# A change to a kernel

A Trainium2 kernel in Tile for eight cores. Each change is traced through the code before it is run; then its result is given, and at the end why.

## The reference

~~~python
import math
import jax, jax.numpy as jnp
from jax import lax
import numpy as np
D_MODEL = 1024
BATCH = 1
SEQ = 512
DEPTH = 1
DEC_BATCH = 1
DEC_SEQ = 1024
PAST_LEN = 128
HEAD_DIM = 64
N_Q_HEADS = 8
N_KV_HEADS = 2
GROUP = N_Q_HEADS // N_KV_HEADS
ATTN_W = N_Q_HEADS * HEAD_DIM
KV_W = N_KV_HEADS * HEAD_DIM
POOL_WINDOWS = (2, 4, 8, 16)
POOL_CH = 128
POOL_W = POOL_CH * len(POOL_WINDOWS)
MIX_W = ATTN_W + POOL_W
IN_W = ATTN_W + 2 * KV_W + POOL_W
D_FF = 4 * D_MODEL
PLE_DIM = 256
GRID_W = 64
ROPE_THETA = 10000.0
ROPE_PAIRS = HEAD_DIM // 4
Q_BLOCK = 128
EPS = 1e-6
kernel_name = "hybrid_gqa_pool_encoder"
def _rmsnorm(x, g):
    xf = x.astype(jnp.float32)
    y = xf * lax.rsqrt(jnp.mean(xf * xf, axis=-1, keepdims=True) + EPS)
    return (y * g.astype(jnp.float32)).astype(x.dtype)
def _grid_angles(T):
    rows = T // GRID_W
    row = jnp.repeat(jnp.arange(rows, dtype=jnp.float32), GRID_W)
    col = jnp.tile(jnp.arange(GRID_W, dtype=jnp.float32), rows)
    inv_freq = ROPE_THETA ** (-jnp.arange(ROPE_PAIRS, dtype=jnp.float32) / ROPE_PAIRS)
    return row[:, None] * inv_freq[None, :], col[:, None] * inv_freq[None, :]
def _rope_half(x, ang):
    x1, x2 = x[..., :ROPE_PAIRS], x[..., ROPE_PAIRS:]
    c = jnp.cos(ang)[None, :, None, :]
    s = jnp.sin(ang)[None, :, None, :]
    return jnp.concatenate([x1 * c - x2 * s, x2 * c + x1 * s], axis=-1)
def _axial_rope(x, ang_row, ang_col):
    xf = x.astype(jnp.float32)
    half = HEAD_DIM // 2
    y = jnp.concatenate([_rope_half(xf[..., :half], ang_row),
                         _rope_half(xf[..., half:], ang_col)], axis=-1)
    return y.astype(x.dtype)
def _attention(q, k, v, q_g, k_g):
    B, T = q.shape[0], q.shape[1]
    ang_row, ang_col = _grid_angles(T)
    q = _axial_rope(_rmsnorm(q, q_g), ang_row, ang_col)
    k = _axial_rope(_rmsnorm(k, k_g), ang_row, ang_col)
    scale = 1.0 / math.sqrt(HEAD_DIM)
    nb = T // Q_BLOCK
    qb = q.reshape(B, nb, Q_BLOCK, N_KV_HEADS, GROUP, HEAD_DIM).transpose(1, 0, 2, 3, 4, 5)
    def block(qi):
        s = jnp.einsum('bqkgd,bskd->bkgqs', qi, k).astype(jnp.float32) * scale
        p = jax.nn.softmax(s, axis=-1).astype(v.dtype)
        return jnp.einsum('bkgqs,bskd->bqkgd', p, v)
    o = lax.map(block, qb)
    return o.transpose(1, 0, 2, 3, 4, 5).reshape(B, T, ATTN_W)
def _pool_mixer(u, w_pool, pool_scale):
    B, T, C = u.shape
    uf = u.astype(jnp.float32)
    cs = jnp.concatenate([jnp.zeros((B, 1, C), jnp.float32), jnp.cumsum(uf, axis=1)], axis=1)
    t = jnp.arange(T)
    outs = []
    for g, w in enumerate(POOL_WINDOWS):
        half = w // 2
        lo = jnp.clip(t - half, 0, T)
        hi = jnp.clip(t + half, 0, T)
        csg = cs[:, :, g * POOL_CH:(g + 1) * POOL_CH]
        win_sum = jnp.take(csg, hi, axis=1) - jnp.take(csg, lo, axis=1)
        mean = win_sum / (hi - lo).astype(jnp.float32)[None, :, None]
        outs.append(mean - uf[:, :, g * POOL_CH:(g + 1) * POOL_CH])
    d = jnp.stack(outs, axis=2).astype(u.dtype)
    y = jnp.einsum('btgc,gcd->btgd', d, w_pool).reshape(B, T, C)
    return y * pool_scale
def _layer(h, p_i, norm_mix_g, w_in, q_norm_g, k_norm_g, w_pool, pool_scale, w_out,
           norm_mlp_g, w_up, w_down, norm_ple_g, w_ple_gate, w_ple_proj):
    B, T, _ = h.shape
    a = _rmsnorm(h, norm_mix_g)
    z = a @ w_in
    q = z[..., :ATTN_W].reshape(B, T, N_Q_HEADS, HEAD_DIM)
    k = z[..., ATTN_W:ATTN_W + KV_W].reshape(B, T, N_KV_HEADS, HEAD_DIM)
    v = z[..., ATTN_W + KV_W:ATTN_W + 2 * KV_W].reshape(B, T, N_KV_HEADS, HEAD_DIM)
    u = z[..., ATTN_W + 2 * KV_W:]
    o_attn = _attention(q, k, v, q_norm_g, k_norm_g)
    o_pool = _pool_mixer(u, w_pool, pool_scale)
    h = h + jnp.concatenate([o_attn, o_pool], axis=-1) @ w_out
    m = _rmsnorm(h, norm_mlp_g)
    h = h + jnp.square(jax.nn.relu(m @ w_up)) @ w_down
    gate = jax.nn.sigmoid((_rmsnorm(h, norm_ple_g) @ w_ple_gate).astype(jnp.float32)).astype(h.dtype)
    h = h + gate * (p_i @ w_ple_proj)
    return h
def _trunk(x, p, norm_mix_g, w_in, q_norm_g, k_norm_g, w_pool, pool_scale, w_out,
           norm_mlp_g, w_up, w_down, norm_ple_g, w_ple_gate, w_ple_proj, final_norm_g):
    h = x
    for i in range(DEPTH):
        h = _layer(h, p[i], norm_mix_g[i], w_in[i], q_norm_g[i], k_norm_g[i], w_pool[i],
                   pool_scale[i], w_out[i], norm_mlp_g[i], w_up[i], w_down[i],
                   norm_ple_g[i], w_ple_gate[i], w_ple_proj[i])
    return _rmsnorm(h, final_norm_g)
def setup_float32(seed: int = 0) -> dict:
    key = jax.random.key(0)
    ks = jax.random.split(key, 20)
    f32 = jnp.float32
    def nrm(k, shape, scale):
        return jax.random.normal(k, shape, f32) * scale
    def gain(k, shape):
        return 1.0 + 0.05 * jax.random.normal(k, shape, f32)
    return {
        "x_prompt": nrm(ks[0], (BATCH, SEQ, D_MODEL), 1.0),
        "x_sample": nrm(ks[1], (DEC_BATCH, DEC_SEQ, D_MODEL), 1.0),
        "p_prompt": nrm(ks[2], (DEPTH, BATCH, SEQ, PLE_DIM), 1.0),
        "p_sample": nrm(ks[3], (DEPTH, DEC_BATCH, DEC_SEQ, PLE_DIM), 1.0),
        "norm_mix_g": gain(ks[4], (DEPTH, D_MODEL)),
        "w_in": nrm(ks[5], (DEPTH, D_MODEL, IN_W), D_MODEL ** -0.5),
        "q_norm_g": gain(ks[6], (DEPTH, HEAD_DIM)),
        "k_norm_g": gain(ks[7], (DEPTH, HEAD_DIM)),
        "w_pool": nrm(ks[8], (DEPTH, len(POOL_WINDOWS), POOL_CH, POOL_CH), POOL_CH ** -0.5),
        "pool_scale": gain(ks[9], (DEPTH, POOL_W)),
        "w_out": nrm(ks[10], (DEPTH, MIX_W, D_MODEL), MIX_W ** -0.5),
        "norm_mlp_g": gain(ks[11], (DEPTH, D_MODEL)),
        "w_up": nrm(ks[12], (DEPTH, D_MODEL, D_FF), D_MODEL ** -0.5),
        "w_down": nrm(ks[13], (DEPTH, D_FF, D_MODEL), D_FF ** -0.5),
        "norm_ple_g": gain(ks[14], (DEPTH, D_MODEL)),
        "w_ple_gate": nrm(ks[15], (DEPTH, D_MODEL, D_MODEL), D_MODEL ** -0.5),
        "w_ple_proj": nrm(ks[16], (DEPTH, PLE_DIM, D_MODEL), PLE_DIM ** -0.5),
        "final_norm_g": gain(ks[17], (D_MODEL,)),
    }
def reference_float32(x_prompt, x_sample, p_prompt, p_sample, norm_mix_g, w_in, q_norm_g, k_norm_g,
              w_pool, pool_scale, w_out, norm_mlp_g, w_up, w_down, norm_ple_g, w_ple_gate,
              w_ple_proj, final_norm_g):
    y_prompt = _trunk(x_prompt, p_prompt, norm_mix_g, w_in, q_norm_g, k_norm_g, w_pool, pool_scale,
                      w_out, norm_mlp_g, w_up, w_down, norm_ple_g, w_ple_gate, w_ple_proj, final_norm_g)
    y_sample = _trunk(x_sample, p_sample, norm_mix_g, w_in, q_norm_g, k_norm_g, w_pool, pool_scale,
                      w_out, norm_mlp_g, w_up, w_down, norm_ple_g, w_ple_gate, w_ple_proj, final_norm_g)
    return (y_prompt, y_sample)
_drawn_inputs = setup_float32
def setup_float32(seed=0):
    import zlib
    import numpy as np
    out = dict(_drawn_inputs(seed))
    spreads = {}
    factors = {'q_norm_g': 8.0, 'k_norm_g': 8.0, 'norm_ple_g': 24.969}
    for name, (base, spread) in spreads.items():
        noise = np.random.default_rng([zlib.crc32(name.encode()), seed]).standard_normal(out[name].shape)
        drawn = base * np.exp(spread * noise) if base else spread * noise
        out[name] = __import__('jax').numpy.asarray(drawn.astype(out[name].dtype))
    for name, factor in factors.items():
        out[name] = (out[name] * factor).astype(out[name].dtype)
    return out
def setup_inputs():
    return {k: jnp.asarray(v).astype(jnp.bfloat16) for k, v in setup_float32(0).items()}
def reference(**inputs):
    out = reference_float32(**{k: v.astype(jnp.float32) for k, v in inputs.items()})
    return jax.tree.map(lambda v: v.astype(jnp.bfloat16), out)
~~~

## The kernel

This version passes the check below. Parts that the changes do not touch are left out, as marked.

~~~python
import ml_dtypes
import numpy as np
import concourse.bass as bass
from concourse import mybir
from concourse.libnrt import PhysicalAddress, get_dma_mask_from_physical, logical_to_physical_core_id
BF = mybir.dt.bfloat16
HF = mybir.dt.float16
F32 = mybir.dt.float32
ACT = mybir.ActivationFunctionType
ALU = mybir.AluOpType
AX = mybir.AxisListType
SHARD = ("core_a", "core_b", "hbm")
GROUPS = [list(range(8))]
EPS = 1e-6
def input_shard_spec():
    return {
        "p_prompt": (None, None, SHARD, None),
        "p_sample": (None, None, SHARD, None),
    }
def _routes(arm):
    node = arm.node_id_4 & 1
    first = arm.logical - arm.logical % 8
# ... lines 23 to 34 left out
def _root_routes(arm):
    node = arm.node_id_4 & 1
    first = arm.logical - arm.logical % 8
    me, root = (logical_to_physical_core_id(c, node, trn_type="TRN2") for c in (arm.logical, first))
    mask = get_dma_mask_from_physical(me, root)
    eng = [e for e in range(16) if mask >> e & 1][-8:]
    assert len(eng) == 8 and get_dma_mask_from_physical(me, me) == 0xFFFF
    a, b = PhysicalAddress.from_phys(root), PhysicalAddress.from_phys(me)
    return arm.logical % 8, (a.rid, a.pnc, sum(1 << e for e in eng)), (b.rid, b.pnc, 0xFFFF)
def _rope_table(T):
    t = np.arange(T)
    inv = 10000.0 ** (-np.arange(16, dtype=np.float32) / 16)
    ar = (t // 64).astype(np.float32)[:, None] * inv[None]
    ac = (t % 64).astype(np.float32)[:, None] * inv[None]
    C = np.concatenate([np.cos(ar), np.cos(ar), np.cos(ac), np.cos(ac)], 1)
    S = np.concatenate([-np.sin(ar), np.sin(ar), -np.sin(ac), np.sin(ac)], 1)
    return np.stack([C / 8, S / 8, C, S], 1).astype(np.float32)
def _pool_bands():
    B = np.zeros((8, 224, 4, 192), np.float32)
# ... lines 54 to 71 left out
def kernel(tc, ins, outs):
# ... lines 73 to 79 left out
    def manual_dep(later, earlier, why):
        tc.add_manual_dep(
            later.ins,
            earlier.ins.name,
            mybir.DependencyInfo(mybir.DependencyClass.Sync, mybir.DependencyReason.DATA),
            reason=why,
        )
# ... lines 87 to 89 left out
    with ExitStack() as top:
        cst = top.enter_context(tc.tile_pool(name="cst", bufs=1))
        wbig = top.enter_context(tc.tile_pool(name="wbig", bufs=1))
        psA = top.enter_context(tc.tile_pool(name="psA", bufs=2, space=bass.MemoryType.PSUM))
        psB = top.enter_context(tc.tile_pool(name="psB", bufs=4, space=bass.MemoryType.PSUM))
        def tA():
            return psA.tile([128, 1024], F32, name="A", tag="A")
        def tB(shape, dt=F32):
            return psB.tile(shape, dt, name="B", tag="B")
        ph = ExitStack()
        pa = ph.enter_context(tc.tile_pool(name="pa", bufs=1))
# ... lines 101 to 111 left out
        ident_h = cst.tile([128, 128], HF, name="ident_h")
        nc.scalar.dma_start(ident_h[:], idh_d[:, :])
        gmix = cst.tile([128, 8], BF, name="gmix")
        gmlp = cst.tile([128, 8], BF, name="gmlp")
        gple = cst.tile([128, 8], BF, name="gple")
        gqk = pa.tile([128, 4, 64], BF, name="gqk")
        with nc.allow_non_contiguous_dma(reason="gains"):
            nc.scalar.dma_start(gmix[:], ins["norm_mix_g"][0].rearrange("(k p) -> p k", p=128))
        for i, nm in enumerate(("q_norm_g", "k_norm_g")):
            nc.scalar.dma_start(gqk[:, 2 * i, :], ins[nm][0:1, :].broadcast_to([128, 64]))
        win = wbig.tile([128, 8, 1280], BF, name="win", tag="win")
        win_r = ins["w_in"][0].rearrange("(k p) n -> p k n", p=128)
        pid = nc.sync.partition_id()
        xS = cst.tile([128, 1024], BF, name="xS")
        nc.sync.dma_start(xS[:], x_s[bass.ds(pid * 128, 128), :])
        xA = pa.tile([96, 1024], BF, name="xA")
        nc.sync.dma_start(xA[0:64, :], x_p[bass.ds(pid * 64, 64), :])
        nc.scalar.dma_start(win[:, :, 512:768], win_r[:, :, 512:768])
        rope_s = pa.tile([128, 4, 64], F32, name="rope_s")
        rope_p = pa.tile([128, 4, 64], F32, name="rope_p")
        nc.sync.dma_start(rope_s[:], rope_s_d[bass.ds(pid * 128, 128)])
        nc.sync.dma_start(win[:, :, 0:512], win_r[:, :, 0:512])
        for c in range(2):
            nc.sync.dma_start(rope_p[c * 64 : (c + 1) * 64], rope_p_d[bass.ds(pid * 64, 64)])
        for i, (src, at) in enumerate(
            (
                (x_s, (pid * 128 + 128) % 1024),
# ... lines 139 to 145 left out
        bS = pa.tile([128, 4, 192], HF, name="bS")
        bA = pa.tile([96, 4, 192], HF, name="bA")
        band_r = band_d[bass.ds(pid, 1)].rearrange("a p g t -> (a p) g t")
        wpool = pa.tile([128, 4, 128], BF, name="wpool")
        pS = pa.tile([128, 256], BF, name="pS")
        pP = pa.tile([64, 256], BF, name="pP")
        wpl = pa.tile([128, 2, 1024], BF, name="wpl")
        i64 = cst.tile([64, 64], F32, name="i64")
        pscale_b = cst.tile([128, 4], BF, name="pscale_b")
        pscale = cst.tile([128, 4], F32, name="pscale")
        fgT = cst.tile([128, 8], BF, name="fgT")
        ones = cst.tile([128, 1], BF, name="ones")
        ones64 = cst.tile([64, 128], F32, name="ones64")
        ident_b = cst.tile([128, 128], BF, name="ident_b")
        ident = ident_b[:]
        ident16 = cst.tile([128, 128], BF, name="ident16")
        mhalf = cst.tile([128, 8], F32, name="mhalf")
        nc.gpsimd.memset(mhalf[:], -0.5)
        minv = cst.tile([128, 1], F32, name="minv")
        nc.gpsimd.memset(minv[:], -1.0)
        def power(pool, ss, n, w, scale, eps, exps, name):
            v = pool.tile([n, w], F32, name=name + "_v")
            nc.vector.tensor_scalar(v[:], ss, scale, eps, op0=ALU.mult, op1=ALU.add)
            r = pool.tile([n, w], F32, name=name + "_r")
            nc.gpsimd.tensor_tensor(r[:], v[:], exps[0:n, 0:w], ALU.pow)
            return r
        kS = pa.tile([128, 8, 2, 128], HF, name="kS")
        kP = pa.tile([128, 2, 8, 64], HF, name="kP")
        vS = pa.tile([128, 8, 2, 65], BF, name="vS")
        vP = pa.tile([128, 4, 2, 65], BF, name="vP")
        qS = pa.tile([128, 2, 512], HF, name="qS")
        qP = pa.tile([128, 512], HF, name="qP")
        aT = pa.tile([128, 8, 224], HF, name="aT")
        nc.gpsimd.memset(qS[64:128], 0.0)
        nc.gpsimd.memset(qP[64:128], 0.0)
        warm = pa.tile([128, 512], HF, name="warm", tag="uS")
        nc.vector.memset(warm[:], 0.0)
        wps = tA()
        def keep_warm(n):
            for _ in range(n):
                nc.tensor.matmul(wps[:, 0:512], warm[:, 0:128], warm[:], start=True, stop=True)
        keep_warm(15)
        two16 = float(np.array([16.0, 16.0], np.float16).view(np.float32)[0])
        nc.vector.memset(kS[64:128].rearrange("p r g t -> p (r g t)").bitcast(F32), two16)
# ... lines 190 to 196 left out
        vl = pa.tile([128, 2, 65], BF, name="vl")
        vp = pa.tile([64, 2, 65], BF, name="vp")
        nmax = pa.tile([128, 3, 4, 4], BF, name="nmax")
# ... lines 200 to 204 left out
        gmix_f = cst.tile([128, 8], F32, name="gmix_f")
# ... lines 206 to 210 left out
        junk = pa.tile([128, 1024], BF, name="junk")
        ss1 = pa.tile([128, 4], F32, name="ss1")
        xnS = pa.tile([128, 1024], HF, name="xnS")
        xnA = pa.tile([96, 1024], HF, name="xnA")
# ... lines 215 to 218 left out
        rA = pa.tile([96, 2], F32, name="rA")
        def rows_square(lo, hi):
            nc.scalar.activation(junk[lo:hi], xA[lo:hi], ACT.Square, accum_out=ss1[lo:hi, 2:3])
        def rows_power(lo, hi):
            nc.vector.tensor_scalar(rA[lo:hi, 0:1], ss1[lo:hi, 2:3], 1.0 / 1024, EPS, op0=ALU.mult, op1=ALU.add)
            nc.gpsimd.tensor_tensor(rA[lo:hi, 1:2], rA[lo:hi, 0:1], mhalf[lo:hi, 0:1], ALU.pow)
        def rows_scale(lo, hi):
            nc.vector.tensor_scalar(xnA[lo:hi], xA[lo:hi], rA[lo:hi, 1:2], None, op0=ALU.mult)
# ... lines 227 to 232 left out
        def transposed(src, n, dt=BF, p0=0):
            tp = tB([128, 8, 128], dt)
            idt = (ident if dt == BF else ident_h[:])[p0:, p0:]
            for k in range(8):
                nc.tensor.transpose(tp[:, k, 0:n], src[:, k * 128 : (k + 1) * 128], idt[0:n, 0:n])
            return tp
        def gained(tp, n, dst, g):
            for c in range(2):
                nc.vector.tensor_tensor(
                    dst[:, 4 * c : 4 * c + 4, :],
                    tp[:, 4 * c : 4 * c + 4, 0:n],
                    g[:, 4 * c : 4 * c + 4].unsqueeze(2).to_broadcast([128, 4, n]),
                    ALU.mult,
                )
        tps = []
        for c in range(2):
            tp = tB([128, 4, 128], HF)
            for k in range(4):
                nc.tensor.transpose(tp[:, k, :], xnS[:, (4 * c + k) * 128 : (4 * c + k + 1) * 128], ident_h[:])
            tps.append(tp)
        keep_warm(3)
        for k in range(8):
            nc.scalar.activation(aT[:, k, 0:128], tps[k // 4][:, k % 4, :], ACT.Copy, scale=gmix_f[:, k : k + 1])
        tpP = transposed(xnA[0:64], 64, HF)
        gained(tpP, 64, aT[:, :, 128:192], gmix)
        tok = {"s": (0, 128), "p": (128, 64)}
        class Rope:
            def __init__(self, nm, ps, H, which, n, out):
                self.nm, self.ps, self.H, self.which, self.n, self.out = nm, ps, H, which, n, out
                self.key = "%s%d" % (nm, which)
                self.sq = pa.tile([n, H, 64], F32, name="sq" + self.key, tag="sq%d" % which)
                self.t1 = pa.tile([n, H, 64], F32, name="t1" + self.key, tag="t1%d" % which, bufs=1 + which)
                self.t2 = pa.tile([n, H, 64], F32, name="t2" + self.key, tag="t2%d" % which)
            def square(self):
                nc.scalar.activation(self.sq[:], self.ps.rearrange("p (h d) -> p h d", h=self.H), ACT.Square)
            def turn(self):
                n, H, ps, t2 = self.n, self.H, self.ps, self.t2
                C = cs[self.nm][0:n, 2 * self.which, :]
                S = cs[self.nm][0:n, 2 * self.which + 1, :].rearrange("p (h c i) -> p h c i", h=2, c=2)
# ... lines 272 to 283 left out
            def rstd(self):
                ss = pa.tile([self.n, self.H], F32, name="ss" + self.key)
                nc.vector.tensor_reduce(ss[:], self.sq[:], AX.X, ALU.add)
                self.r = power(pa, ss[:], self.n, self.H, 1.0 / 64, EPS, mhalf, "r" + self.key)
            def add(self):
                nc.vector.tensor_add(self.t1[:], self.t1[:], self.t2[:])
            def scale(self):
                nc.vector.tensor_tensor(
                    self.out, self.t1[:], self.r[:].unsqueeze(2).to_broadcast([self.n, self.H, 64]), ALU.mult
                )
        kvs, kns, qps, qn = {}, {}, {}, {}
        def kv_proj(nm):
            o, n = tok[nm]
            kv = kvs[nm] = tB([n, 256])
            for k in range(8):
                nc.tensor.matmul(kv[:], aT[:, k, o : o + n], win[:, k, 512:768], start=k == 0, stop=k == 7)
            kns[nm] = pa.tile([n, 2, 64], HF, name="kn" + nm)
            rp = Rope(nm, kv[:, 0:128], 2, 1, n, kns[nm][:])
            rp.square()
            nc.scalar.copy(
                (vl if nm == "s" else vp)[:, :, 0:64], kv[:, 128:256].rearrange("p (g d) -> p g d", g=2)
            )
            return rp
        qps["p"], qps["s"] = tA(), tA()
        qn["s"] = pa.tile([128, 8, 64], HF, name="qns")
        qn["p"] = pa.tile([128, 4, 64], HF, name="qnp")
        def q_proj_s(ks):
            for k in ks:
                nc.tensor.matmul(qps["s"][:, 0:512], aT[:, k, 0:128], win[:, k, 0:512], start=k == 0, stop=k == 7)
        def q_proj_p(ks):
            for k in ks:
                for c in range(2):
                    nc.tensor.matmul(
                        qps["p"][c * 64 : (c + 1) * 64, 0:256],
                        aT[:, k, 128:192],
                        win[:, k, c * 256 : (c + 1) * 256],
                        start=k == 0,
                        stop=k == 7,
                    )
        def k_transposed(nm):
            o, n = tok[nm]
            tp = tB([64, 2, n], HF)
            for g in range(2):
                nc.tensor.transpose(tp[:, g, :], kns[nm][:, g, :], ident_h[0:n, 0:n])
            kl = pa.tile([64, 2, n], HF, name="kl" + nm)
            return kl, nc.scalar.copy(kl[:], tp[:])
        nc.gpsimd.tensor_tensor(rope_p[:], rope_p[:], gqk[:], ALU.mult)
        kp = kv_proj("p")
# ... lines 332 to 348 left out
        for arm in tc.SwitchCoreId([mybir.EngineType.Pool], n=256):
# ... lines 350 to 357 left out
            ):
                cc.remote_dma_fused(
                    [
                        bass.RemoteDMATransfer(
                            dma_engine_mask=m,
                            srcs=[bass.Src(src)],
                            dsts=[bass.Dst(dst, rid=rid, pnc=pnc, write_sem=sem.sem)],
                        )
                        for rid, pnc, m in routes
# ... lines 367 to 373 left out
        d = nc.sync.dma_start(bS[:], band_r[0:128])
        manual_dep(d, first_kv, "exchange first")
        nc.sync.dma_start(bA[:], band_r[128:224])
        nc.sync.dma_start(wpool[:], ins["w_pool"][0].rearrange("g c d -> c g d"))
# ... lines 378 to 386 left out
        wout = wbig.tile([128, 8, 1024], BF, name="wout", tag="wo")
        d = nc.sync.dma_start(wout[:], ins["w_out"][0].rearrange("(k p) n -> p k n", p=128))
        manual_dep(d, last_kv, "exchange first")
        up_r = ins["w_up"][0].rearrange("(k p) n -> p k n", p=128)
        dn_r = ins["w_down"][0].rearrange("(k p) n -> p k n", p=128)
        wup, wdn = [], [None] * 4
        for j in range(4):
            wup.append(wbig.tile([128, 8, 1024], BF, name="wup%d" % j, tag="up%d" % j))
# ... lines 395 to 397 left out
        def load_down(j, pool, tag):
            t = wdn[j] = pool.tile([128, 8, 1024], BF, name="wdn%d" % j, tag=tag)
            for c in range(2):
                nc.sync.dma_start(t[:, 4 * c : 4 * c + 4, :], dn_r[:, j * 8 + 4 * c : j * 8 + 4 * c + 4, :])
# ... lines 402 to 404 left out
        oT = cst.tile([128, 8, 192], BF, name="oT")
        mS = cst.tile([128, 1024], BF, name="mS", tag="mS")
        mT = cst.tile([128, 8, 192], BF, name="mT", tag="T")
        uS = pa.tile([128, 512], HF, name="uS", tag="uS")
        uA = pa.tile([96, 512], HF, name="uA")
        def u_part(up_, o, n, ks):
            for k in ks:
                nc.tensor.matmul(up_[:], aT[:, k, o : o + n], win[:, k, 768:1280], start=k == 0, stop=k == 7)
        def u_proj(u, o, n):
            up_ = tB([n, 512])
            u_part(up_, o, n, range(8))
            nc.scalar.copy(u[:], up_[:])
        def q_transposed(g):
            tp = tB([64, 4, 128], HF)
            for h in range(4):
                nc.tensor.transpose(tp[:, h, :], qn["s"][:, 4 * g + h, :], ident_h[:])
            nc.scalar.copy(qS[0:64, g, :], tp[:].rearrange("p h t -> p (h t)"))
        qp_.rstd()
        q_proj_s(range(8))
# ... lines 424 to 435 left out
        nc.scalar.copy(
            qP[0:64, :].rearrange("p (a h t) -> p h a t", a=2, h=4),
            tp[:].rearrange("p h (a t) -> p h a t", a=2),
        )
        tph = []
        for c in range(2):
            tp = tB([128, 4, 32], HF)
            for k in range(4):
                nc.tensor.transpose(
                    tp[:, k, :], xnA[64:96, (4 * c + k) * 128 : (4 * c + k + 1) * 128], ident_h[64:96, 64:96]
                )
            tph.append(tp)
        nc.vector.tensor_tensor(
            aT[:, 0:4, 192:224], tph[0][:], gmix[:, 0:4].unsqueeze(2).to_broadcast([128, 4, 32]), ALU.mult
# ... lines 450 to 453 left out
        def q_scaled(g):
            for h in range(4 * g, 4 * g + 4):
                nc.scalar.activation(qn["s"][:, h, :], qs.t1[:, h, :], ACT.Copy, scale=qs.r[:, h : h + 1])
        nc.gpsimd.tensor_copy(pscale[:], pscale_b[:])
        pT = pa.tile([128, 2, 192], BF, name="pT")
        dT = pa.tile([128, 4, 192], HF, name="dT")
        def p_transposed():
            tpp = tB([128, 2, 192], BF)
            for k in range(2):
                nc.tensor.transpose(tpp[:, k, 0:128], pS[:, k * 128 : (k + 1) * 128], ident)
                nc.tensor.transpose(tpp[:, k, 128:192], pP[:, k * 128 : (k + 1) * 128], ident[0:64, 0:64])
            nc.vector.tensor_copy(pT[:], tpp[:])
        def windows(gg):
            dps = tB([128, 2, 192])
            for g in range(2):
                c0 = (2 * gg + g) * 128
                nc.tensor.matmul(dps[:, g, :], uS[:, c0 : c0 + 128], bS[:, 2 * gg + g, :], start=True, stop=False)
                nc.tensor.matmul(dps[:, g, :], uA[:, c0 : c0 + 128], bA[:, 2 * gg + g, :], start=False, stop=True)
            nc.vector.tensor_copy(dT[:, 2 * gg : 2 * gg + 2, :], dps[:])
        def pool_out(gg):
            yp = tB([128, 2, 192])
            for g in (2 * gg, 2 * gg + 1):
                nc.tensor.matmul(yp[:, g % 2, :], wpool[:, g, :], dT[:, g, :], start=True, stop=True)
            for g in (2 * gg, 2 * gg + 1):
                nc.vector.tensor_scalar(oT[:, 4 + g, :], yp[:, g % 2, :], pscale[:, g : g + 1], None, op0=ALU.mult)
        pleS = cst.tile([128, 1024], F32, name="pleS")
        pleP = cst.tile([128, 8, 64], F32, name="pleP")
        def token_major(wt, actT, ks, ps, first=None, last=None, cols=range(2)):
            ks = list(ks)
            first = ks[0] if first is None else first
            last = ks[-1] if last is None else last
            for k in ks:
                for c in cols:
                    s = slice(c * 512, (c + 1) * 512)
                    nc.tensor.matmul(ps[:, s], actT[:, k, 0:128], wt(k)[:, s], start=k == first, stop=k == last)
        def feature_major(wt, actT, ks, ps, first=None, last=None):
            ks = list(ks)
            first = ks[0] if first is None else first
            last = ks[-1] if last is None else last
            n = actT.shape[2]
            for k in ks:
                for f in range(8):
                    nc.tensor.matmul(
                        ps[:, f, :],
                        wt(k)[:, f * 128 : (f + 1) * 128],
                        actT[:, k, n - 64 : n],
                        start=k == first and f == 0,
                        stop=k == last,
                        skip_group_check=True,
                    )
        def ple(part):
            if part == 2:
                pl = tB([128, 8, 64])
                feature_major(lambda k: wpl[:, k, :], pT, range(2), pl)
                nc.vector.tensor_scalar(pleP[:], pl[:], 0.5, None, op0=ALU.mult)
                return
            pl = tB([128, 512])
            s = slice(part * 512, (part + 1) * 512)
            for k in range(2):
                nc.tensor.matmul(pl[:], pT[:, k, 0:128], wpl[:, k, s], start=k == 0, stop=k == 1)
            nc.vector.tensor_scalar(pleS[:, s], pl[:], 0.5, None, op0=ALU.mult)
        onS = pa.tile([128, 512], BF, name="onS")
        onP = pa.tile([128, 4, 64], BF, name="onP")
        def max_s(h, copied=False):
            g = h // 4
            sc = tA()
            for c in range(2):
                nc.tensor.matmul(
                    sc[:, c * 512 : (c + 1) * 512],
                    qS[:, g, (h % 4) * 128 : (h % 4 + 1) * 128],
                    kS[:, 4 * c : 4 * c + 4, g, :],
                    start=True,
                    stop=True,
                )
            dst = nmax[:, g, h % 4, h % 4 : h % 4 + 1]
            if not copied:
                nc.vector.tensor_reduce(dst, sc[:], AX.X, ALU.max, negate=True)
                return
            nc.scalar.copy(junk[:], sc[:])
            nc.vector.tensor_scalar(junk[:], junk[:], -1.0, 3.0e38, op0=ALU.mult, op1=ALU.min, accum_out=dst)
        def max_p(i):
            sc = tA()
            nc.tensor.matmul(
                sc[:, 0:512], qP[:, i * 128 : (i + 1) * 128], kP[:, i // 2].rearrange("p r t -> p (r t)"), start=True, stop=True
            )
            nc.vector.tensor_reduce(nmax[:, 2, i, i : i + 1], sc[:, 0:512], AX.X, ALU.max, negate=True)
        def augment(i, dst):
            rb = tB([128, 512])
            for j in range(4):
                nc.tensor.matmul(
                    rb[64:68, j * 128 : (j + 1) * 128], nmax[:, i, j, :], ident16[:], start=True, stop=True
                )
            nc.scalar.copy(dst, rb[64:68, :])
        def finish_heads(o4, n, dst, nm):
            rec = pa.tile([128, n], F32, name="rec" + nm)
            nc.vector.reciprocal(rec[:], o4[:, :, 64])
            nc.vector.tensor_tensor(dst, o4[:, :, 0:64], rec[:].unsqueeze(2).to_broadcast([128, n, 64]), ALU.mult)
        def probs(sT):
            pe = pa.tile([128, 512], BF, name="pe", tag="pe", bufs=4)
            nc.scalar.activation(pe[:], sT[:], ACT.Exp)
            return pe
        def scores_s(g, r):
            sT = tB([128, 512])
            nc.tensor.matmul(sT[:], kS[:, r, g, :], qS[:, g, :], start=True, stop=True)
            return probs(sT)
        def mix_s(o4, g, r, pe):
            for h in range(4):
                nc.tensor.matmul(
                    o4[:, h, :],
                    pe[:, h * 128 : (h + 1) * 128],
                    vS[:, r, g, :],
                    start=r == 0 and h == 0,
                    stop=r == 7,
                    skip_group_check=True,
                )
        def scores_p(b):
            sT = tB([128, 512])
            for g in range(2):
                nc.tensor.matmul(
                    sT[:, g * 256 : (g + 1) * 256],
                    kP[:, g, 2 * b : 2 * b + 2, :].rearrange("p r t -> p (r t)"),
                    qP[:, g * 256 : (g + 1) * 256],
                    start=True,
                    stop=True,
                )
            return probs(sT)
        def mix_p(o4, b, pe):
            for i in range(4):
                nc.tensor.matmul(
                    o4[:, i, :],
                    pe[:, i * 128 : (i + 1) * 128],
                    vP[:, b, i // 2, :],
                    start=b == 0 and i == 0,
                    stop=b == 3,
                    skip_group_check=True,
                )
        wo_k = lambda k: wout[:, k, :]
        def wo_sample(ks, cols=range(2), last=None):
            for c in cols:
                for k in ks:
                    nc.tensor.matmul(
                        ops[c][:, 0:512],
                        oT[:, k, 0:128],
                        wout[:, k, c * 512 : (c + 1) * 512],
                        start=False,
                        stop=k == last,
                    )
        with nc.allow_low_precision(reason="row max rounded to bf16, the same in numerator and denominator"):
            max_p(0)
            max_p(1)
            uap = tB([96, 512])
            u_part(uap, 128, 96, range(4))
            q_scaled(0)
            q_transposed(0)
            q_scaled(1)
            max_p(2)
            max_p(3)
            u_part(uap, 128, 96, range(4, 6))
            max_s(0)
            u_part(uap, 128, 96, range(6, 8))
            max_s(1, True)
            nc.scalar.copy(uA[:], uap[:])
            q_transposed(1)
            augment(2, qP[64:68, :])
            max_s(2)
            max_s(3, True)
            windows(0)
            windows(1)
            late = [scores_p(0)]
            max_s(4)
            late.append(scores_p(1))
            max_s(5, True)
            p_transposed()
            late.append(scores_p(2))
            augment(0, qS[64:68, 0, :])
            max_s(6)
            late.append(scores_p(3))
            o4p = tB([128, 4, 65])
            for b in range(4):
                mix_p(o4p, b, late[b])
            sg = [(g, r) for g in range(2) for r in range(8)]
            pes = [scores_s(0, 0), scores_s(0, 1)]
            max_s(7)
            finish_heads(o4p, 4, onP[:], "p")
            for i in range(16):
                g, r = sg[i]
                if i == 5:
                    augment(1, qS[64:68, 1, :])
                if i < 14:
                    pes.append(scores_s(*sg[i + 2]))
                if i in (0, 1):
                    pool_out(i)
                if i == 2:
                    ple(0)
                if i == 3:
                    to = tB([64, 4, 128], BF)
                    for j in range(4):
                        nc.tensor.transpose(to[:, j, :], onP[:, j, :], ident)
                    nc.vector.tensor_copy(oT[0:64, 0:4, 128:192], to[:, :, 0:64])
                    nc.vector.tensor_copy(oT[64:128, 0:4, 128:192], to[:, :, 64:128])
                if i == 6:
                    ple(1)
                if i == 7:
                    ops = [tA(), tA()]
                    for c in range(2):
                        nc.tensor.matmul(
                            ops[c][:, 0:512], ident, xS[:, c * 512 : (c + 1) * 512], start=True, stop=False
                        )
                if r == 0:
                    o4 = tB([128, 4, 65])
                mix_s(o4, g, r, pes[i])
                if i == 7:
                    finish_heads(o4, 4, onS[:, 0:256].rearrange("p (h d) -> p h d", h=4), "s0")
                if i == 9:
                    to = tB([128, 2, 128], BF)
                    for k in range(2):
                        nc.tensor.transpose(to[:, k, :], onS[:, k * 128 : (k + 1) * 128], ident)
                    nc.vector.tensor_copy(oT[:, 0:2, 0:128], to[:])
                    ple(2)
                if i in (8, 10, 11, 12, 13, 14):
                    wo_sample([{8: 4, 10: 5, 11: 6, 12: 7, 13: 0, 14: 1}[i]])
        finish_heads(o4, 4, onS[:, 256:512].rearrange("p (h d) -> p h d", h=4), "s1")
        opp = tB([128, 8, 64])
        for f in range(8):
            nc.tensor.matmul(
                opp[:, f, :],
                xA[0:64, f * 128 : (f + 1) * 128],
                ident[0:64, 0:64],
                start=f == 0,
                stop=False,
                skip_group_check=True,
            )
        feature_major(wo_k, oT, [4, 5, 6], opp, first=-1, last=-1)
        to = tB([128, 2, 128], BF)
        for k in range(2):
            nc.tensor.transpose(to[:, k, :], onS[:, 256 + k * 128 : 256 + (k + 1) * 128], ident)
        nc.vector.tensor_copy(oT[:, 2:4, 0:128], to[:])
        feature_major(wo_k, oT, [7], opp, first=-1, last=-1)
        for c in range(2):
            wo_sample([2, 3], [c], last=3)
        nc.vector.tensor_copy(mS[:, 0:512], ops[0][:, 0:512])
        nc.scalar.copy(mS[:, 512:1024], ops[1][:, 0:512])
        feature_major(wo_k, oT, [0], opp, first=-1, last=-1)
        gmlp_f = cst.tile([128, 8], F32, name="gmlp_f")
        nc.gpsimd.tensor_copy(gmlp_f[:], gmlp[:])
        tps = []
        for c in range(2):
            tp = tB([128, 4, 128], BF)
            for k in range(4):
                nc.tensor.transpose(tp[:, k, :], mS[:, (4 * c + k) * 128 : (4 * c + k + 1) * 128], ident)
            tps.append(tp)
            feature_major(wo_k, oT, [1 + c], opp, first=-1, last=-1)
        nc.vector.tensor_tensor(
            mT[:, 0:4, 0:128], tps[0][:], gmlp[:, 0:4].unsqueeze(2).to_broadcast([128, 4, 128]), ALU.mult
        )
        for k in range(4, 8):
            nc.scalar.activation(mT[:, k, 0:128], tps[1][:, k - 4, :], ACT.Copy, scale=gmlp_f[:, k : k + 1])
        feature_major(wo_k, oT, [3], opp, first=-1)
        ph.close()
        lt = top.enter_context(tc.tile_pool(name="lt", bufs=1, reuse_waits="tile"))
        load_down(3, lt, "dn3")
        hS = lt.tile([128, 1024], F32, name="hS")
        hP = lt.tile([128, 8, 64], F32, name="hP")
        def square_rows(h, w, nm):
            jk = lt.tile([128, w], BF, name="jk", tag="jk%d" % w)
            ss = lt.tile([128, 1], F32, name="ss" + nm)
            nc.scalar.activation(jk[:], h, ACT.Square, accum_out=ss[:])
            return ss
        def gain_cols(g, lo, n):
            return g[:, lo : lo + n].unsqueeze(2).to_broadcast([128, n, 64])
        def token_cols(r, n):
            return r[:].unsqueeze(1).to_broadcast([128, n, 64])
        def square_cols(lo, n, nm):
            sq = lt.tile([128, n, 64], BF, name="sq" + nm, tag="sqP", bufs=2)
            nc.scalar.activation(sq[:], hP[:, lo : lo + n, :], ACT.Square)
            return sq
        def col_sums(sqs, tot, copies=1):
            for c in range(copies):
                for i, sq in enumerate(sqs):
                    n = 8 // len(sqs)
                    for k in range(n):
                        nc.tensor.matmul(
                            tot[c * 64 : (c + 1) * 64, :],
                            sq[:, k, :],
                            ones[:],
                            start=i == 0 and k == 0,
                            stop=i == len(sqs) - 1 and k == n - 1,
                        )
        def col_diag(r, nm):
            dg = lt.tile([64, 64], F32, name="dg" + nm, tag="dg")
            nc.vector.tensor_scalar(dg[:], i64[:], r[0:64, 0:1], None, op0=ALU.mult)
            return dg
        def diag_cols(dg, nm):
            rb = tB([128, 64])
            nc.tensor.matmul(rb[:], ones64[:], dg[:], start=True, stop=True)
            out = lt.tile([128, 64], F32, name="rc" + nm, tag="rc")
            nc.vector.tensor_copy(out[:], rb[:])
            return out
        hn = lt.tile([128, 8, 64], F32, name="hn", tag="thP")
        nc.vector.tensor_copy(hP[:], opp[:])
        nc.vector.tensor_copy(hS[:, 0:512], ops[0][:, 0:512])
        nc.scalar.copy(hS[:, 512:1024], ops[1][:, 0:512])
        ssS = square_rows(hS[:], 1024, "n2s")
        sqP = square_cols(0, 8, "n2p")
        rT = lt.tile([128, 32, 192], BF, name="rT")
        def up(lo, n, f0):
# ... lines 760 to 764 left out
            for j, k in order:
                f = f0 + j
                nc.tensor.matmul(
# ... lines 768 to 771 left out
                    stop=k == 7,
                    skip_group_check=True,
                )
            t = lt.tile([128, per, n], BF, name="relu", tag="relu", bufs=3)
# ... lines 776 to 792 left out
        wgt = wbig.tile([128, 8, 1024], BF, name="wgt", tag="wo")
        nc.sync.dma_start(wgt[:], ins["w_ple_gate"][0].rearrange("(k p) n -> p k n", p=128))
        fg = lt.tile([128, 1024], BF, name="fg")
        nc.sync.dma_start(fg[:], ins["final_norm_g"][:].unsqueeze(0).broadcast_to([128, 1024]))
        recS = wbig.tile([128, 8, 1024], BF, name="recS", tag="up0")
        recP = wbig.tile([128, 8, 512], BF, name="recP", tag="up1")
        recP2 = wbig.tile([128, 8, 512], BF, name="recP2", tag="up2")
        nT = cst.tile([128, 8, 192], BF, name="nT", tag="T")
        nS = cst.tile([128, 1024], BF, name="nS", tag="mS")
        oS = lt.tile([128, 1024], BF, name="oS")
        oP = lt.tile([128, 512], BF, name="oP")
        thS = lt.tile([128, 1024], F32, name="thS")
        thP = lt.tile([128, 8, 64], F32, name="thP", tag="thP")
        hf = lt.tile([128, 4, 2, 64], BF, name="hf")
        ssF = lt.tile([128, 3], F32, name="ssF")
        def post(cc, a, b, route, sem):
            rid, pnc, m = route
            cc.remote_dma_fused(
                [
                    bass.RemoteDMATransfer(
                        dma_engine_mask=m,
                        srcs=[bass.Src(a)],
                        dsts=[bass.Dst(b, rid=rid, pnc=pnc, write_sem=sem.sem)],
                    )
                ]
            )
        def send(cc, pieces):
            for arm in tc.SwitchCoreId([mybir.EngineType.Pool], n=256):
                me, root, own = _root_routes(arm)
                for src, dst, sem in pieces:
                    post(cc, src, dst[:, me], root, sem)
# ... lines 824 to 834 left out
        L, R = slice(0, 512), slice(512, 1024)
        wg_k = lambda k: wgt[:, k, :]
        dS = tA()
        token_major(wdn_k, rT, range(32), dS)
        dP = tB([128, 8, 64])
        for s in (L, R):
            nc.vector.scalar_tensor_tensor(hS[:, s], dS[:, s], r2S[:, 0:1], hS[:, s], op0=ALU.mult, op1=ALU.add)
            nc.scalar.copy(nS[:, s], hS[:, s])
        feature_major(wdn_k, rT, range(6), dP, last=31)
        tps = []
        for c in range(2):
            tp = tB([128, 4, 128], BF)
            for k in range(4):
                nc.tensor.transpose(tp[:, k, :], nS[:, (4 * c + k) * 128 : (4 * c + k + 1) * 128], ident)
            feature_major(wdn_k, rT, range(6 + 2 * c, 8 + 2 * c), dP, first=0, last=31)
            nc.vector.tensor_tensor(
                nT[:, 4 * c : 4 * c + 4, 0:128],
# ... lines 852 to 855 left out
        ss3 = lt.tile([128, 2], F32, name="ss3")
        def square_half(s, ss):
            jk = lt.tile([128, 512], BF, name="jk", tag="jk512")
            nc.scalar.activation(jk[:], hS[:, s], ACT.Square, accum_out=ss)
        for c, s in enumerate((L, R)):
            square_half(s, ss3[:, c : c + 1])
        nc.vector.tensor_add(ss3[:, 0:1], ss3[:, 0:1], ss3[:, 1:2])
        r3S = power(lt, ss3[:, 0:1], 128, 1, 4.0 / 1024, 4 * EPS, mhalf, "n3s")
        for c, s in enumerate((L, R)):
            gS = tB([128, 512])
            for k in range(8):
# ... lines 867 to 869 left out
            nc.vector.tensor_add(hS[:, s], hS[:, s], thS[:, s])
        for c, s in enumerate((L, R)):
            square_half(s, ssF[:, c : c + 1])
        feature_major(wdn_k, rT, range(10, 32), dP, first=0)
        nc.vector.tensor_add(ssF[:, 0:1], ssF[:, 0:1], ssF[:, 1:2])
        r4S = power(lt, ssF[:, 0:1], 128, 1, 1.0 / 1024, EPS, mhalf, "n4s")
# ... lines 876 to 878 left out
        for c in range(2):
            hc, pc = hP[:, 4 * c : 4 * c + 4, :], dP[:, 4 * c : 4 * c + 4, :]
            nc.vector.tensor_add(hc, hc, pc)
            nc.vector.tensor_tensor(nT[:, 4 * c : 4 * c + 4, 128:192], hc, gain_cols(gple, 4 * c, 4), ALU.mult)
            sqs.append(square_cols(4 * c, 4, "n3p%d" % c))
        gP = tB([128, 8, 64])
        tot = tB([128, 1])
        feature_major(wg_k, nT, range(4), gP, last=7)
# ... lines 887 to 889 left out
        feature_major(wg_k, nT, range(4, 8), gP, first=0)
# ... lines 891 to 924 left out
~~~

## The check

Each version is built for the chip and then run in the instruction-level simulator with its race detector on. The run must end, and the outputs must be finite and agree with the reference within bounds. A version can fail by a data race, a semaphore race, a deadlock, NaN or inf, wrong values, a read of memory that it has not written, or a refusal by the build. The simulator fills memory that was never written with NaN and refuses most reads of bytes that still belong to an earlier tile. Tile gives a tile its slot at its first write; tiles of one tag take their slots in the order in which the code first writes them, while other ready work may be reordered; a deadlock over slots is found when the kernel is built. The race detector takes semaphore waits and drains, with what follows from them, as order. Queue order serves between TensorE's matmuls and transposes, except in the row-tile case below; on another engine it does not order a compute instruction's write after an earlier compute instruction's read, whatever the distance. It also counts as data races, when nothing orders them, two engines on one PSUM bank and 32-partition quadrant, reads included; two matmuls from different row tiles of one tiling mode into one bank and quadrant; and two Pool instructions in which different Q7 cores both read or both write the same 16 partitions, the cores being counted from each operand's start partition. A wait on an engine's compute instruction covers its earlier compute instructions. Most reads of SBUF or PSUM bytes last written under another tensor's name are refused, padding included.

## Change 1, to the kernel above

~~~diff
--- before.py
+++ after.py
@@ -250,10 +250,10 @@
             for k in range(4):
                 nc.tensor.transpose(tp[:, k, :], xnS[:, (4 * c + k) * 128 : (4 * c + k + 1) * 128], ident_h[:])
             tps.append(tp)
-        keep_warm(3)
         for k in range(8):
             nc.scalar.activation(aT[:, k, 0:128], tps[k // 4][:, k % 4, :], ACT.Copy, scale=gmix_f[:, k : k + 1])
         tpP = transposed(xnA[0:64], 64, HF)
+        keep_warm(2)
         gained(tpP, 64, aT[:, :, 128:192], gmix)
         tok = {"s": (0, 128), "p": (128, 64)}
         class Rope:
@@ -501,6 +501,11 @@
                         stop=k == last,
                         skip_group_check=True,
                     )
+        def sample_out(g):
+            to = tB([128, 2, 128], BF)
+            for k in range(2):
+                nc.tensor.transpose(to[:, k, :], onS[:, (2 * g + k) * 128 : (2 * g + k + 1) * 128], ident)
+            nc.vector.tensor_copy(oT[:, 2 * g : 2 * g + 2, 0:128], to[:])
         def ple(part):
             if part == 2:
                 pl = tB([128, 8, 64])
@@ -606,73 +611,70 @@
             q_scaled(0)
             q_transposed(0)
             q_scaled(1)
-            max_p(2)
-            max_p(3)
+            max_s(0)
+            max_s(1, True)
             u_part(uap, 128, 96, range(4, 6))
-            max_s(0)
+            max_s(2)
             u_part(uap, 128, 96, range(6, 8))
-            max_s(1, True)
             nc.scalar.copy(uA[:], uap[:])
+            max_s(3, True)
             q_transposed(1)
-            augment(2, qP[64:68, :])
-            max_s(2)
-            max_s(3, True)
-            windows(0)
-            windows(1)
-            late = [scores_p(0)]
             max_s(4)
-            late.append(scores_p(1))
-            max_s(5, True)
-            p_transposed()
-            late.append(scores_p(2))
             augment(0, qS[64:68, 0, :])
-            max_s(6)
-            late.append(scores_p(3))
-            o4p = tB([128, 4, 65])
-            for b in range(4):
-                mix_p(o4p, b, late[b])
-            sg = [(g, r) for g in range(2) for r in range(8)]
-            pes = [scores_s(0, 0), scores_s(0, 1)]
-            max_s(7)
-            finish_heads(o4p, 4, onP[:], "p")
-            for i in range(16):
-                g, r = sg[i]
-                if i == 5:
+            rounds = [(g, r) for g in range(3) for r in range(8 if g < 2 else 4)]
+            def score(g, r):
+                return scores_s(g, r) if g < 2 else scores_p(r)
+            def fill(i):
+                if i in (0, 2):
+                    windows(i // 2)
+                if i in (1, 5):
+                    max_s(5 + i // 2, True)
+                if i == 3:
+                    max_s(6)
+                if i == 4:
+                    p_transposed()
+                if i == 6:
                     augment(1, qS[64:68, 1, :])
-                if i < 14:
-                    pes.append(scores_s(*sg[i + 2]))
-                if i in (0, 1):
-                    pool_out(i)
-                if i == 2:
-                    ple(0)
-                if i == 3:
-                    to = tB([64, 4, 128], BF)
-                    for j in range(4):
-                        nc.tensor.transpose(to[:, j, :], onP[:, j, :], ident)
-                    nc.vector.tensor_copy(oT[0:64, 0:4, 128:192], to[:, :, 0:64])
-                    nc.vector.tensor_copy(oT[64:128, 0:4, 128:192], to[:, :, 64:128])
-                if i == 6:
-                    ple(1)
+                    max_p(2)
                 if i == 7:
-                    ops = [tA(), tA()]
+                    max_p(3)
+                if i in (8, 9):
+                    pool_out(i - 8)
+                if i == 10:
+                    sample_out(0)
+                if i == 11:
                     for c in range(2):
                         nc.tensor.matmul(
                             ops[c][:, 0:512], ident, xS[:, c * 512 : (c + 1) * 512], start=True, stop=False
                         )
+                if i in (12, 13, 14, 15):
+                    wo_sample([i - 8])
+                if i == 13:
+                    augment(2, qP[64:68, :])
+                if i in (16, 17):
+                    wo_sample([i - 16])
+                    ple(i - 16)
+                if i == 18:
+                    sample_out(1)
+                    ple(2)
+            dsts = [onS[:, g * 256 : (g + 1) * 256].rearrange("p (h d) -> p h d", h=4) for g in range(2)] + [onP[:]]
+            pes = [score(*rounds[0]), score(*rounds[1])]
+            for i, (g, r) in enumerate(rounds):
+                if i == 11:
+                    ops = [tA(), tA()]
+                if i < 18:
+                    pes.append(score(*rounds[i + 2]))
+                fill(i)
                 if r == 0:
                     o4 = tB([128, 4, 65])
-                mix_s(o4, g, r, pes[i])
-                if i == 7:
-                    finish_heads(o4, 4, onS[:, 0:256].rearrange("p (h d) -> p h d", h=4), "s0")
-                if i == 9:
-                    to = tB([128, 2, 128], BF)
-                    for k in range(2):
-                        nc.tensor.transpose(to[:, k, :], onS[:, k * 128 : (k + 1) * 128], ident)
-                    nc.vector.tensor_copy(oT[:, 0:2, 0:128], to[:])
-                    ple(2)
-                if i in (8, 10, 11, 12, 13, 14):
-                    wo_sample([{8: 4, 10: 5, 11: 6, 12: 7, 13: 0, 14: 1}[i]])
-        finish_heads(o4, 4, onS[:, 256:512].rearrange("p (h d) -> p h d", h=4), "s1")
+                (mix_p if g == 2 else mix_s)(*((o4, r, pes[i]) if g == 2 else (o4, g, r, pes[i])))
+                if i in (7, 15, 19):
+                    finish_heads(o4, 4, dsts[g], "abc"[g])
+            to = tB([64, 4, 128], BF)
+            for j in range(4):
+                nc.tensor.transpose(to[:, j, :], onP[:, j, :], ident)
+            nc.vector.tensor_copy(oT[0:64, 0:4, 128:192], to[:, :, 0:64])
+            nc.vector.tensor_copy(oT[64:128, 0:4, 128:192], to[:, :, 64:128])
         opp = tB([128, 8, 64])
         for f in range(8):
             nc.tensor.matmul(
@@ -683,17 +685,12 @@
                 stop=False,
                 skip_group_check=True,
             )
-        feature_major(wo_k, oT, [4, 5, 6], opp, first=-1, last=-1)
-        to = tB([128, 2, 128], BF)
-        for k in range(2):
-            nc.tensor.transpose(to[:, k, :], onS[:, 256 + k * 128 : 256 + (k + 1) * 128], ident)
-        nc.vector.tensor_copy(oT[:, 2:4, 0:128], to[:])
-        feature_major(wo_k, oT, [7], opp, first=-1, last=-1)
         for c in range(2):
             wo_sample([2, 3], [c], last=3)
+            feature_major(wo_k, oT, [4 + c], opp, first=-1, last=-1)
         nc.vector.tensor_copy(mS[:, 0:512], ops[0][:, 0:512])
         nc.scalar.copy(mS[:, 512:1024], ops[1][:, 0:512])
-        feature_major(wo_k, oT, [0], opp, first=-1, last=-1)
+        feature_major(wo_k, oT, [6, 7], opp, first=-1, last=-1)
         gmlp_f = cst.tile([128, 8], F32, name="gmlp_f")
         nc.gpsimd.tensor_copy(gmlp_f[:], gmlp[:])
         tps = []
@@ -702,13 +699,13 @@
             for k in range(4):
                 nc.tensor.transpose(tp[:, k, :], mS[:, (4 * c + k) * 128 : (4 * c + k + 1) * 128], ident)
             tps.append(tp)
-            feature_major(wo_k, oT, [1 + c], opp, first=-1, last=-1)
+            feature_major(wo_k, oT, [c], opp, first=-1, last=-1)
         nc.vector.tensor_tensor(
             mT[:, 0:4, 0:128], tps[0][:], gmlp[:, 0:4].unsqueeze(2).to_broadcast([128, 4, 128]), ALU.mult
         )
         for k in range(4, 8):
             nc.scalar.activation(mT[:, k, 0:128], tps[1][:, k - 4, :], ACT.Copy, scale=gmlp_f[:, k : k + 1])
-        feature_major(wo_k, oT, [3], opp, first=-1)
+        feature_major(wo_k, oT, [2, 3], opp, first=-1)
         ph.close()
         lt = top.enter_context(tc.tile_pool(name="lt", bufs=1, reuse_waits="tile"))
         load_down(3, lt, "dn3")
~~~

### Trace

1. The hunks, in order.
   - `keep_warm(3)` goes and `keep_warm(2)` comes after `transposed(xnA[0:64], 64, HF)`: `wps` (tag A), `warm` (tag uS).
   - New `sample_out(g)`: one tag-B bank, `onS`, `oT[:, 2g:2g+2, 0:128]`.
   - The attention block is reordered: `max_s`, `max_p`, `augment`, `windows`, `pool_out`, `ple`, `wo_sample` move into `fill(i)`; 20 `rounds` replace 16; the prompt heads come last. It touches tags A, B, `pe`, and `qS`, `qP`, `nmax`, `oT`.
   - The transposes of `onP` move after the loop.
   - The `feature_major(wo_k, ...)` slices become [4], [5], [6, 7], [0], [1], [2, 3].

2. `keep_warm(2)`. It writes `wps[:, 0:512]` with `start=True, stop=True` and nothing printed reads that result. `wps` holds one A slot; `qps["p"]` and `qps["s"]` are first written later in code than the new call, so the slot order is kept. `warm` is last read before `uS`, which shares its tag, is written. Closed, as far as printed lines go; lines 332 to 348 are left out.

3. PSUM space and slots. Tag A: 4096 bytes a partition, two slots, four banks. Tag B: one bank each, four slots. Together eight banks, unchanged. Is a slot cycle possible in B? `uap` is held from `u_part(uap, 128, 96, range(4))` to `nc.scalar.copy(uA[:], uap[:])`, with only `q_transposed(0)` between; that tile is freed by its own copy. In the loop `o4` is held for a group, each `sT` is freed by its Exp, and each filler is freed by its own copy. `o4` of the next group is first written after `finish_heads` of the last in code. No tile waits on something coded after a later B tile that it blocks.

4. Tag A and `ops`. `max_s(5)` at i=1, `max_s(6)` at i=3, `max_s(7)` at i=5 (5 + 5 // 2), `max_p(2)` at i=6, `max_p(3)` at i=7. `ops = [tA(), tA()]` is set at i=11 before `fill(11)` writes both, and no A tile is asked for in the remaining rounds. `fill` and `wo_sample` take `ops` from the enclosing scope, bound by then. The identity matmul has `start=True` at i=11, the first `wo_sample` with `start=False` is at i=12. The accumulation order holds.

5. `pe` slots: tag `pe` has `bufs=4`. At round i, `pes[i]`, `pes[i+1]`, `pes[i+2]` are live, three tiles. `if i < 18` covers indices 2 to 19 after the two initial ones, so `pes` has 20 entries for 20 rounds. Fits.

6. Are the row-max rows in place before the scores that need them? The scheme: `qS[64:128]` and `qP[64:128]` are memset to 0.0, `kS[64:128]` holds 16.0, and `augment` puts the negated row max through `ident16` into rows 64:68, so that `scores_s` gives score minus max before `probs` applies Exp.
   - g=0: `max_s(0)` to `max_s(3, True)` precede `augment(0, qS[64:68, 0, :])`, which precedes `pes = [score(*rounds[0]), score(*rounds[1])]`. In order.
   - g=2: `max_p(0)`, `max_p(1)` before the loop, `max_p(2)` at i=6, `max_p(3)` at i=7, `augment(2, ...)` in `fill(13)`. `rounds[16]` is (2, 0), scored at i=14. In order.
   - g=1: `rounds[8]` is (1, 0). It is scored when i + 2 = 8, that is at i=6. The loop body reads `pes.append(score(*rounds[i + 2]))` and only then `fill(i)`. `augment(1, qS[64:68, 1, :])` stands under `if i == 6` inside `fill`. So at i=6 `scores_s(1, 0)` is traced first, then the augment.

7. Can scheduling repair that? Dependencies follow traced order: the matmul of `scores_s(1, 0)` reads all of `qS[:, 1, :]`, the later `nc.scalar.copy(dst, rb[64:68, :])` writes rows 64:68 of it, so the copy waits for the read. The score reads the memset zeros. There is no race and no unwritten byte; the data are simply without the maximum. In the earlier code `augment(1, ...)` was at i == 5, ahead of the append at i=6, so the pair is inverted by this change. Rounds 9 to 15 do read augmented rows.

8. How large is the unshifted score? The setup multiplies `q_norm_g` and `k_norm_g` by 8. After the RMS norm a head of 64 values has norm about 8, times 8 is 64, for q and for k; `_rope_table` carries the 1/8 in the q part. The dot product over 8 then has a spread of about 64 * 64 / 8 / sqrt(64) = 64. fp32 exp overflows above about 88.7, some 1.4 spreads. Round (1, 0) covers 128 keys by 512 query columns, so several thousand entries pass it on every core. The Trainium skill's ScalarE page gives fp32 compute for ACTIVATE, and bf16 output has the same exponent range, so those entries of `pe` become inf.

9. Where inf goes: `mix_s(o4, 1, 0, pes[8])` multiplies inf with `vS` values of both signs, giving inf or NaN in `o4[:, h, 0:64]`; column 64, which `finish_heads` reciprocates as the softmax sum, becomes inf. The reciprocal is 0, and 0 * inf is NaN in `onS[:, 256:512]`. `sample_out(1)` transposes that against the identity, `oT[:, 2:4, 0:128]` takes it, and `wo_sample([2, 3], ...)` spreads it over the sample rows.

10. Remaining places. `sample_out(0)` at i=10 follows `finish_heads` of i=7; `sample_out(1)` at i=18 follows that of i=15. `pool_out(0)`, `pool_out(1)` at i=8, 9 follow `windows(0)`, `windows(1)` at i=0, 2 and precede `wo_sample([4])` to `[7]` at i=12 to 15. `ple` at i=16 to 18 follows `p_transposed()` at i=4. `wo_sample([0])`, `[1]` come at i=16, 17. The `onP` transposes follow `finish_heads` at i=19.

11. `feature_major` slices over `opp` cover k = 4, 5, 6, 7, 0, 1, 2, 3 once each; `first=-1` leaves the start to the `xA` matmul at f == 0, and the last call with `last` defaulting to 3 stops the group. `oT[0:64, 0:4, 128:192]` and its other half are written before the first slices that read k = 0 to 3. Nothing is lost there.

12. Weighing: slots, tags, group flags and fill order hold, so the build should go through and no race appears. The certain fault on every schedule is `scores_s(1, 0)` being traced before `augment(1, ...)` at i=6, with exponents far beyond fp32 range. The forecast is inf in `pe` and NaN behind it, rather than merely finite wrong values.

Verdict before the run: it produces NaN or inf (chance of passing: 3 in 100).

### Result

The version produced NaN or inf.

~~~text
concourse.bass_interp.WorkerFailure: Worker process crashed during simulation: 1 (exit code 1), 3 (exit code 1), 4 (exit code 1), 5 (exit code 1), 6 (exit code 1), 7 (exit code 1)
Worker 1 raised bass_rust.NonfiniteError: dt.float32@B_1891_set:[[512, 128], [1, 512]]_acted has 5514 nonfinite elements, 8.4136962890625%
(The other workers' errors are in this exception's `raised`, and on stderr.)
~~~

## Trying a fix

Step 6 found it: `scores_s(1, 0)` is traced before `augment(1, ...)` at i=6. Worker 1's `B_1891` is a 128 by 512 tag-B tile read by an activation, fitting that score's Exp; 5514 of 65536 elements are 8.41 percent, near step 8's tail.

~~~diff
--- before.py
+++ after.py
@@ -634,6 +634,7 @@
                 if i == 4:
                     p_transposed()
+                if i == 5:
+                    augment(1, qS[64:68, 1, :])
                 if i == 6:
-                    augment(1, qS[64:68, 1, :])
                     max_p(2)
                 if i == 7:
~~~

In `fill(5)` the augment now follows `max_s(7, True)`, the last of the four maxima it needs, and precedes the append at i=6, so rounds 8 to 15 all read shifted rows. Its `rb` takes one tag-B slot beside `o4` and the score tile of round 7 and is freed by its own copy. No space is added. The prompt order in step 6 already holds. A second fault hidden behind the NaN is the remaining risk, chiefly in left-out lines. Chance of passing: 90 in 100.

The patched version passed the check.

The run confirms that moving the one call cures the fault, and shows no second fault behind the NaN in the simulator; the patched version was not run on a chip. It keeps the change's other moves. `augment` now shares round 5 with `max_s(7, True)`. Calling `fill(i)` ahead of the append looks like another mend, but was not tried.

## Why change 1 failed

The deciding rule is Tile's: a read takes what the code order has written by then, and a write coded later waits for it. Before the change, `augment(1, ...)` stood under `if i == 5` and ahead of that round's append, so every g=1 score followed it. A chip would be harmed too: the ScalarE page gives fp32 compute, and even a finite result would mix an unshifted round 8 with shifted rounds 9 to 15 in one softmax (not run).

The trace in hindsight. The forecast was right. Steps 6 to 8 decided it: the inverted pair at i=6, the zeros it reads, and the spread of 64. The run confirms nonfinite values at the activation. Step 8's "on every core" is not settled, since the message lists workers 1, 3, 4, 5, 6 and 7. Step 9's path to the output was not observed, and its softmax sum in column 64 rests on left-out lines that likely fill `vS`. Step 2 leans on left-out lines for other readers of `warm`. The findings of steps 3 to 5 and 11, that slots, tags and group flags hold, are supported by the patched version, which moves only the one `augment` call.

To carry over. When a software-pipelined loop that issues its scores ahead of their use is rewritten, find the iteration that issues each group's first score and check that the write it depends on, here `augment`, comes before that append, in the same iteration or an earlier one.
